# A change to a kernel

A Trainium2 kernel in Tile. Each change is traced through the code before it is run; then its result is given, and at the end why.

## The inputs

From the reference program:

~~~python
D_MODEL = 1024
BATCH = 1
SEQ = 256
DEPTH = 2
CHUNK = 64
Q_BLOCK = 128
EPS = 1e-6
MAX_OFFSET = 4096
HG_HEADS = 4
HG_DK = 128
HG_DV = 128
HG_WIDTH = HG_HEADS * HG_DV
MLA_HEADS = 8
MLA_NOPE = 64
MLA_ROPE = 32
MLA_V = 64
MLA_Q_LORA = 384
MLA_KV_LORA = 256
MLA_DQK = MLA_NOPE + MLA_ROPE
MLA_WIDTH = MLA_HEADS * MLA_V
ROPE_BASE = 10000.0
N_EXPERTS = 16
N_GROUPS = 4
EXPERTS_PER_GROUP = N_EXPERTS // N_GROUPS
TOPK_GROUPS = 1
TOP_K = 2
D_EXPERT = 512
IN_SIZES = (HG_HEADS * HG_DK,
            HG_HEADS * HG_DK,
            HG_HEADS * HG_DV,
            HG_WIDTH,
            MLA_Q_LORA,
            MLA_KV_LORA,
            MLA_ROPE,
            2 * D_MODEL)
IN_COLS = int(sum(IN_SIZES))
IN_SPLITS = tuple(int(v) for v in np.cumsum(IN_SIZES)[:-1])
GRID_W = 64
CTX_LEN = 256
N_MIXERS = 4
BLOCK = 128
WINDOW = 128
WIN_HEADS = 16
WIN_KV = 4
WIN_HD = 64
AX_HEADS = 8
AX_KV = 2
AX_HD = 128
ML_HEADS = 4
ML_DK = 128
ML_DV = 256
ML_CHUNK = 128
D_FF = 2816
def setup_inputs(seed=0):
    out = dict(first_inputs(seed))
    for name, value in second_inputs(seed + 1).items():
        if name != "x":
            out[name + "_2"] = value
    return out
def setup_inputs(seed=0):
    import zlib
    import numpy as np
    out = dict(_drawn_inputs(seed))
    spreads = {}
    factors = {'norm1_g': 3.889,
     'hg_lb_logits': 3.277,
     'hg_norm_g': 3.274,
     'q_norm_g': 3.676,
     'kv_norm_g': 5.863,
     'win_q_norm_2': 8.0,
     'win_k_norm_2': 8.0,
     'win_sink_2': 8.0}
    for name, (base, spread) in spreads.items():
        noise = np.random.default_rng([zlib.crc32(name.encode()), seed]).standard_normal(out[name].shape)
        drawn = base * np.exp(spread * noise) if base else spread * noise
        out[name] = jnp.asarray(drawn.astype(out[name].dtype))
    for name, factor in factors.items():
        out[name] = (out[name] * factor).astype(out[name].dtype)
    return out
~~~

## The kernel

This version passes the check below. Parts that the changes do not touch are left out, as marked.

~~~python
from contextlib import ExitStack, contextmanager, nullcontext
import numpy as np
import concourse.bass as bass
import concourse.tile as tile
from concourse import mybir
from concourse._compat import with_exitstack
F32 = mybir.dt.float32
F32R = mybir.dt.float32r
BF = mybir.dt.bfloat16
I32 = mybir.dt.int32
AF = mybir.ActivationFunctionType
OP = mybir.AluOpType
AX = mybir.AxisListType
PSUM = bass.MemoryType.PSUM
D = 1024
T = 256
KD = D // 128
EPS = 1e-6
NE = 16
SL = 64
# ... lines 21 to 43 left out
        at = sum(x.shape[1] for x in parts)
# ... lines 45 to 58 left out
        same = p[:, None] // m == p[None, :] // m
# ... lines 60 to 87 left out
def tile_kernel(ctx, tc, A, out, dbg=None, stop=None):
    nc = tc.nc
    uid = [0]
    def nm(p="t"):
        uid[0] += 1
        return f"{p}_{uid[0]}"
    def pool(name, bufs=1, space=None, es=ctx, side=None):
        kw = dict(name=name, bufs=bufs)
        if side:
            kw["side"] = side
        if space is not None:
            kw["space"] = space
        return es.enter_context(tc.tile_pool(reuse_waits="tile", **kw))
# ... lines 101 to 104 left out
    ring = pool("ring", bufs=6)
    def ctile(shape, dt=F32, name=None):
        n = name or nm("c")
        return const.tile(shape, dt, name=n, tag=n)
    V, S, G, PE = nc.vector, nc.scalar, nc.gpsimd, nc.tensor
# ... lines 110 to 121 left out
    def widen(es, n):
        ext = pool(nm("ringx"), n, es=es)
        rings.extend([ext] * n)
        es.callback(lambda: [rings.remove(ext) for _ in range(n)])
    def load_w(src, r0, kc, c0, n, q=None):
# ... lines 127 to 135 left out
    cst = ctile([128, _TABLES["tables"].shape[1]], name="cst")
# ... lines 137 to 140 left out
    xtok = [wtile(1, D)[:, 0] for _ in range(2)]
# ... lines 142 to 145 left out
    for i, rows in enumerate(_ROWS):
        n = sum(r for _, r in rows)
# ... lines 148 to 151 left out
    def stage_rows(i, st, queue):
        at = 0
        for name, r in _ROWS[i]:
            if ":" in name:
                base, off = name.split(":")
                flat = A[base].rearrange("l k (n p) -> (l k n) p", p=128)
                src = flat[int(off):int(off) + r]
            else:
                a = A[name]
                pat = {1: "(n p) -> n p", 2: "l (n p) -> (l n) p", 3: "l k (n p) -> (l k n) p"}[len(a.shape)]
                src = a.rearrange(pat, p=128)
            queue.dma_start(st[at:at + r], src)
            at += r
    tp_es = ExitStack()
    tp = pool("trig", 1, es=tp_es)
    first = [tp.tile([128, 128], F32, name=f"stage{i}") for i in range(2)]
    for i in range(2):
        stage_rows(i, first[i], nc.scalar)
    posi = tp.tile([128, T], I32, name="posi")
    nc.scalar.dma_start(posi, A["positions"][0:1, :].to_broadcast([128, T]))
# ... lines 172 to 180 left out
    def later_rows():
        nc.sync.dma_start(rbias, A["router_bias"][None, :].to_broadcast([128, NE]))
        nc.sync.dma_start(sink, A["win_sink_2"].to_broadcast([128, 16]))
# ... lines 184 to 187 left out
    ident = C("ident")
# ... lines 189 to 194 left out
    xT = ctile([128, KD, T], name="xT")
# ... lines 196 to 203 left out
    def sigmoid_(dst, x):
        S.activation(dst, x, AF.Exp, scale=-1.0)
        S.activation(dst, dst, AF.Ln, bias=1.0)
        S.activation(dst, dst, AF.Exp, scale=-1.0)
    flip = [0]
    def evac(dst, src):
        flip[0] ^= 1
        if flip[0]:
            V.tensor_copy(dst, src)
        else:
            S.copy(dst, src)
# ... lines 215 to 221 left out
    def put_cols(pp, i, st):
        n, c0 = stage[i]
        ps = pp.tile([128, 512], F32, name=nm("ps"), tag="ps")
        PE.transpose(ps[:, :n], st[:n], ident[:n, :n])
# ... lines 226 to 228 left out
    put_cols(par, 0, first[0])
# ... lines 230 to 233 left out
    for b, at, v in ((0, SLOTS - 1, 0), (1, SLOTS - 1, 1), (1, SLOTS + 15, 2)):
        V.tensor_copy(crep[b][:, :, at], cact[:, 8 * v:8 * v + 8])
    for t in range(2):
        for g in range(2):
            ps = par.tile([128, 512], F32, name=nm("ps"), tag="ps")
            for k in range(4):
                PE.transpose(ps[:, 128 * k:128 * k + 128], xtok[t][:, 512 * g + 128 * k:512 * g + 128 * k + 128], ident)
            evac(xT[:, 4 * g:4 * g + 4, 128 * t:128 * t + 128], ps.rearrange("p (k t) -> p k t", k=4))
    put_cols(par, 1, first[1])
# ... lines 243 to 252 left out
        V.tensor_scalar(n_, n_, 12582912.0, None, op0=OP.add)
        V.tensor_scalar(n_, n_, 12582912.0, None, op0=OP.subtract)
# ... lines 255 to 274 left out
    V.tensor_copy(identb, ident)
# ... lines 276 to 292 left out
    def ada_init(key):
        m = Obj()
        m.t = ctile([128, 2, 48], name=f"mod{key}")
        mods[key] = m
        return m
    def ada_group(key, js, P, sp):
# ... lines 299 to 304 left out
        ps = P.tile([128, 512], F32, name=nm("ps"), tag="ad")
# ... lines 306 to 311 left out
        S.copy(a, ps)
        p2 = P.tile([128, 4, 128], F32, name=nm("ps"), tag="ad")
        for b in range(4):
            PE.transpose(p2[:, b], a[:, 128 * b:128 * b + 128], ident)
# ... lines 316 to 321 left out
        done.update((key, j) for j in js)
    def mod(key, part, k, v=0):
        assert (key, 2 * part + k // 4) in done
        return mods[key].t[:, v, 8 * part + k:8 * part + k + 1]
    def gain(key, part, gname, goff, name, v=0, t=None, half=None):
# ... lines 327 to 330 left out
        ks = slice(4 * hs[0], 4 * hs[-1] + 4)
# ... lines 332 to 334 left out
    def rstd_of(sumps, n, dst):
        S.activation(dst, sumps, AF.Ln, scale=1.0 / n, bias=epsc[:dst.shape[0]])
        S.activation(dst, dst, AF.Exp, scale=-0.5)
# ... lines 338 to 343 left out
    class Stats:
        def __init__(self, pp, sq, at_once=False):
            self.ps = pp.tile([128, 512], F32, name=nm("ps"), tag="ps")
            self.sq, self.n, self.first = sq, 0, 0 if at_once else KD - 3
        def add(self, k):
# ... lines 349 to 351 left out
            after_square(S.activation(sq, xT[:, k], AF.Square))
            if 0 < n <= self.first:
                V.tensor_tensor(rnorm, rnorm, sq, OP.add)
            if n >= self.first:
                PE.matmul(self.ps[:, :T], ones, rnorm if n == self.first else sq, start=(n == self.first), stop=(n == KD - 1))
            if n == KD - 1:
                rstd_of(self.ps[:, :T], D, rnorm)
    def norm_stats(x, pp, sp, also):
        ps = pp.tile([128, 512], F32, name=nm("ps"), tag="ps")
# ... lines 361 to 365 left out
        r = sp.tile([128, T], F32, name=nm("rs"), tag="rs", bufs=1)
        rstd_of(ps[:, :T], D, r)
        return r
    def split_act(hi, lo, src, lo_eng=None):
        S.copy(hi, src)
        (lo_eng or V).tensor_tensor(lo, src, hi.bitcast(F32), OP.subtract)
    def norm_split(x, gn, sh, pp, sp, w, hh=None, hl=None, before=None, late=None, r=None):
# ... lines 373 to 381 left out
        if late is not None:
            r = norm_stats(x, pp, sp, lambda k: None)
# ... lines 384 to 393 left out
        if before is None:
            r = norm_stats(x, pp, sp, lambda k: V.tensor_scalar(w[k], x[:, k], gn[:, k:k + 1], None, op0=OP.mult))
        else:
            ps = pp.tile([128, 2, T], F32, name=nm("ps"), tag="ps")
# ... lines 398 to 404 left out
            r1 = sp.tile([128, T], F32, name=nm("r1"), tag="r1", bufs=1)
            r = sp.tile([128, T], F32, name=nm("rs"), tag="rs", bufs=1)
            rstd_of(ps[:, 0], D, r1)
            V.tensor_tensor(r, r1, r1, OP.mult)
            V.tensor_tensor(r, r, ps[:, 1], OP.mult)
            rstd_of(r, D, r)
# ... lines 411 to 421 left out
    def pair(hlp, shape):
        n = int(np.prod(shape))
        assert n <= 1024
        r = []
        for p in ("hi", "lo"):
            t = hlp.tile([128, 1024], F32R, name=nm(p), tag="hl")[:, :n]
            if len(shape) > 1:
                names = "abcd"[:len(shape)]
                t = t.rearrange("p (%s) -> p %s" % (" ".join(names), " ".join(names)), **dict(zip(names, shape)))
            r.append(t)
        return r
    def split_to(hi, lo, raw, lo_eng=None):
        S.copy(hi, raw)
        (lo_eng or V).tensor_tensor(lo, raw, hi.bitcast(F32), OP.subtract)
    def split_w(raw, hlp, kc, widths=(128, 128)):
        r, at = [], 0
# ... lines 438 to 446 left out
    def mm3(ps, wh, wl, ah, al, start, stop):
        PE.matmul(ps, wh, ah, start=start, stop=False, skip_group_check=True)
        PE.matmul(ps, wh, al, start=False, stop=False, skip_group_check=True)
        latest[0] = PE.matmul(ps, wl, ah, start=False, stop=stop, skip_group_check=True).ins
    def dense2(pp, ws, a, kc, k0=0, tag="mm"):
        ps = pp.tile([128, 2, T], F32, name=nm("mm"), tag=tag)
        for k in range(kc):
            for b, (wh, wl) in enumerate(ws):
                n = wh.shape[2]
                mm3(ps[:n, b], wh[:, k0 + k], wl[:, k0 + k], a[0](k), a[1](k), k == 0 and b == 0, k == kc - 1)
        return ps
    def dense_tok(pp, ws, hh, hl):
        ps = pp.tile([128, 2, 256], F32, name=nm("mm"), tag="mm")
        for k in range(KD):
            wh, wl = ws[k // 4]
            for t in range(2):
                ts = slice(128 * t, 128 * t + 128)
                mm3(ps[:, t], hh[:, k, ts], hl[:, k, ts], wh[:, k % 4], wl[:, k % 4], k == 0 and t == 0, k == KD - 1)
        return ps
    def weave(steps, fillers):
        fillers = list(fillers)
        for _ in steps:
# ... lines 469 to 472 left out
    def token_mix(l):
        key = (0, l)
        with ExitStack() as es:
            mix_es = ExitStack()
            sq_ = pool("tmq", 1, es=mix_es)
            half = pool("half", HALVES, es=es, side="right")
            hlp = pool("hl", 8, es=es, side="right")
            hp = pool("h", 1, es=es, side="right")
            sp_ = pool("tms", 1, es=es, side="right")
            mixing = ("z", "mk", "at", "st3", "t2", "kpe", "rq", "tb")
            bufs = {"t1": 6, "z": 6, "t2": 4, "ad": 1, "mk": 1, "at": 2, "st3": 2, "kpe": 1, "rq": 1, "tb": 1, "sm": 4}
            class SP:
                def tile(self, shape, dt, name=None, tag=None, bufs=None, bufs_=bufs):
                    tag = {"sq": "t1", "rs": "t1", "adas": "ad", "s2": "t2", "p": "t2", "pT": "t2", "adar": "sm"}.get(tag, tag)
                    return (sq_ if tag in mixing else sp_).tile(shape, dt, name=name, tag=tag, bufs=bufs_[tag])
            sp = SP()
            pp = pool("tmp", 1, PSUM, es)
            def H(shape=(128, 2, T), dt=F32):
                return half.tile(list(shape), dt, name=nm("half"), tag="half")
            class PP:
                def tile(self, shape, dt, name=None, tag=None):
                    return pp.tile(shape, dt, name=name, tag=tag, bufs={"ps": 1, "ad": 1, "mm": 3, "lv": 2, "o": 1}[tag])
            P = PP()
            cst1 = sq_.tile([128, _TABLES["tables1"].shape[1]], F32, name="cst1")
# ... lines 497 to 501 left out
            def bc2(x):
                return x[:, None, :].to_broadcast([x.shape[0], 2, T])
# ... lines 504 to 506 left out
            hl = hp.tile([128, KD, T], F32R, name="hl")
# ... lines 508 to 519 left out
            if l == 0:
                late = [H((128, 3, 128)) for _ in range(2)]
# ... lines 522 to 525 left out
            wt = [H() for _ in range(4)]
            norm_split(xT, None if l == 0 else gn1(), lambda k: mod(key, 0, k), P, sp, [wt[k // 2][:, k % 2] for k in range(KD)], hh, hl,
# ... lines 528 to 532 left out
            R = [Obj() for _ in range(2)]
# ... lines 534 to 556 left out
            def query(s):
# ... lines 558 to 570 left out
                V.tensor_tensor(kd.rearrange("p h (c t) -> p (h c) t", t=64), bl,
                                bl[:, :, 63:64].to_broadcast([128, 8, 64]), OP.subtract)
# ... lines 573 to 575 left out
            def value(s):
# ... lines 577 to 584 left out
                S.copy(r.vt, ps)
# ... lines 586 to 596 left out
            def states(s):
                r = R[s]
                ps = P.tile([128, 2, 2, 128], F32, name=nm("ps"), tag="ps")
                for t in range(2):
                    for i in range(2):
                        PE.transpose(ps[:, t, i], r.kd[:, i, 128 * t:128 * t + 128], ident)
# ... lines 603 to 606 left out
                at_ = [P.tile([128, 4, 128], F32, name=nm("lv"), tag="lv") for _ in range(2)]
                for i in range(2):
                    for c in range(3):
                        rw = slice(64 * (c % 2), 64 * (c % 2) + 64)
                        PE.matmul(at_[c % 2][:, 2 * (c // 2) + i], kdt[rw, c // 2, i], r.vt[rw, c // 2, 128 * i:128 * i + 128],
                                  start=(i == 0 and c < 2), stop=(i == 1), skip_group_check=True)
                S.copy(r.st[:, :, 0], at_[0][:, 0:2])
# ... lines 614 to 617 left out
            def decays(s):
                r = R[s]
                r.Z = []
                for m in (2, 4, 8, 16, 32, 64):
# ... lines 622 to 624 left out
                    V.tensor_tensor(zb, bb, bb[:, :, mh - 1:mh].to_broadcast([128, n, m]), OP.subtract)
# ... lines 626 to 631 left out
            def recur(s):
                r = R[s]
                po = P.tile([128, 2, T], F32, name=nm("o"), tag="o")
                for i in range(2):
                    for t in range(2):
                        ts = slice(128 * t, 128 * t + 128)
                        mk = sp.tile([128, 7, 128], F32, name=nm("mk"), tag="mk")
                        for j0, j1 in ((0, 4), (4, 7)):
                            ps = P.tile([128, 4, 128], F32, name=nm("lv"), tag="lv")
                            for j in range(j0, j1):
                                a_, b_ = (r.Z[j][:, i, ts], r.Z[j][:, i, ts]) if j < 6 else (r.kk[:, i, ts], r.q[:, i, ts])
                                PE.matmul(ps[:, j - j0], a_, b_, start=(j == j0), stop=(j == j1 - 1), skip_group_check=True)
                            V.tensor_tensor(mk[:, j0:j1], ps[:, :j1 - j0], lv[:, j0:j1], OP.mult)
                        at = sp.tile([128, 128], F32, name=nm("at"), tag="at")
                        V.tensor_reduce(at, mk.rearrange("p l t -> p t l"), axis=AX.X, op=OP.add)
                        o = po[:, i]
                        PE.matmul(o[:, ts], r.vt[:, t, 128 * i:128 * i + 128], at, start=(t == 0 and i == 0), stop=False, skip_group_check=True)
                        for c in (2 * t, 2 * t + 1):
                            if c:
                                cs = slice(64 * c, 64 * c + 64)
# ... lines 652 to 656 left out
                pn = P.tile([128, 2, T], F32, name=nm("ps"), tag="ps")
# ... lines 658 to 697 left out
                pq = P.tile([128, 2, T], F32, name=nm("ps"), tag="ps")
# ... lines 699 to 721 left out
            def keys_values():
                raw = load_w(A["w_kv_up"][l], 0, 2, 0, 1024)
                rv = raw.rearrange("p k (h d) -> p k h d", h=8)
                for s in range(2):
# ... lines 726 to 731 left out
                    for b in range(2):
                        kx = M.kx[2 * s + b] = H()
                        for r in (64, 96):
                            S.copy(kx[r:r + 32], M.kpe[r:r + 32, None, :].to_broadcast([32, 2, T]))
                        V.tensor_tensor(kx[0:64], ps[64 * b:64 * b + 64], bc2(M.rq[64 * b:64 * b + 64, 1]), OP.mult)
                pr = P.tile([128, 2, 128], F32, name=nm("ps"), tag="ps")
                for t in range(2):
                    PE.transpose(pr[:, t], M.rq[:, 1, 128 * t:128 * t + 128], ident)
# ... lines 740 to 745 left out
                for t in range(2):
                    ts = slice(128 * t, 128 * t + 128)
                    ps = P.tile([128, 512], F32, name=nm("mm"), tag="mm")
                    for k in range(2):
                        mm3(ps, ka[0](k)[:, ts], ka[1](k)[:, ts], hi[:, k], lo[:, k], k == 0, k == 1)
# ... lines 751 to 755 left out
            tiles = ((0, slice(0, 128)), (1, slice(128, 384)))
            def attend():
                for hb in range(4):
# ... lines 759 to 779 left out
                    for e in range(2):
                        hd = 2 * hb + e
                        pt = P.tile([128, 512], F32, name=nm("ps"), tag="ps")
                        for j in range(3):
                            PE.transpose(pt[:, 128 * j:128 * j + 128], pts[e][:, 128 * j:128 * j + 128], ident)
# ... lines 785 to 848 left out
            ssq = P.tile([128, 512], F32, name=nm("ps"), tag="ps")
            def squares(k):
                sq = sp.tile([128, T], F32, name=nm("sq"), tag="sq") if k else rnorm
                after_square(S.activation(sq, xT[:, k], AF.Square))
# ... lines 853 to 858 left out
                if k == KD - 1:
                    rstd_of(ssq[:, 0:2], D, rtok)
# ... lines 861 to 864 left out
            tp1 = P.tile([128, 512], F32, name=nm("ps"), tag="lv")
            PE.transpose(tp1[0:16, 0:128], g16.rearrange("p a b -> p (a b)"), ident)
            g_row = sp.tile([128, 128], F32, name=nm("grow"), tag="t1")
            V.tensor_copy(g_row[0:16], tp1[0:16, 0:128])
            tp2 = P.tile([128, 512], F32, name=nm("ps"), tag="lv")
            for q in range(4):
                PE.transpose(tp2[0:32, 16 * q:16 * q + 16], g_row[0:16].rearrange("r (c q) -> r q c", q=4)[:, q], ident[0:16, 0:16])
# ... lines 872 to 875 left out
            V.tensor_tensor(wrg, wrt, experts.gn[:, :, None].to_broadcast([128, KD, NE]), OP.mult)
            for k in range(KD):
                PE.matmul(lg[:, 64:64 + NE], mod(key, 3, k).to_broadcast([128, 128]), wrt[:, k], start=(k == 0), stop=(k == KD - 1), skip_group_check=True)
            S.copy(logit0, lg[:, 64:64 + NE])
            for n in range(4):
                ps = dense2(P, split_w(load_w(A["w_out"][l], 0, 8, 256 * n, 256), hlp, 8), mga, 8)
                for e in range(2):
                    k = 2 * n + e
                    V.scalar_tensor_tensor(xT[:, k], ps[:, e], mod(key, 2, k), xT[:, k], op0=OP.mult, op1=OP.add)
                    squares(k)
                    for t in range(2):
                        PE.matmul(lg[:, NE * t:NE * t + NE], xT[:, k, 128 * t:128 * t + 128], wrg[:, k], start=False, stop=(k == KD - 1), skip_group_check=True)
                ada(f"o{n}")
            S.copy(lgs, lg[:, 0:2 * NE].rearrange("p (t e) -> p t e", t=2))
        dump(f"x_tm{l}", xT)
        return experts
    class Experts:
        def __init__(self, l):
            self.l, self.es, self.n = l, ExitStack(), 0
# ... lines 895 to 900 left out
            self.ext = pool(nm("ringx"), 4, es=self.es)
# ... lines 902 to 905 left out
        def turns(self, es):
            widen(es, 6)
            rings.extend([self.ext] * 4)
            es.callback(lambda: [rings.remove(self.ext) for _ in range(4)])
        def spare(self):
            n = len(rings)
            for p in range(len(self.order) - 6, len(self.order)):
                if rings[p % n] is ring:
                    last = [x % n for x in range(len(self.order) - 6, len(self.order))]
                    i = next(i for i in range(n) if i not in last and rings[i] is not ring)
# ... lines 916 to 930 left out
    def moe(l, experts):
        key = (0, l)
        with ExitStack() as es:
            es.enter_context(experts.es)
            wts = experts.wts
            experts.turns(es)
            mp = pool("moe", 1, es=es)
            sp = pool("moes", 2, es=es)
            pp = pool("moep", 1, PSUM, es)
            def ps_(tag="gu", shape=(128, 512)):
                return pp.tile(list(shape), F32, name=nm("ps"), tag=tag, bufs={"gu": 2, "t": 1, "y": 1, "yT": 1}[tag])
            class PP:
                def tile(self, shape, dt, name=None, tag=None):
                    return ps_("gu")
            P = PP()
            xps = ps_("yT", (128, KD, T)).rearrange("p (t a) b -> p t (a b)", t=2)
            for k in range(KD):
                for t in range(2):
                    PE.transpose(xps[:, t, 128 * k:128 * k + 128], xT[:, k, 128 * t:128 * t + 128], ident)
# ... lines 950 to 955 left out
            V.tensor_tensor(bi, sc_, rbias[:, None, :].to_broadcast([128, 2, NE]), OP.add)
            be = sp.tile([128, 4, SL], F32, name=nm("be"), tag="heo", bufs=1).rearrange("p a b -> p (a b)")[:, 0:128].rearrange("p (n i j) -> p n i j", i=4, j=4)
# ... lines 958 to 963 left out
            def ahead(m, v):
                n = m.shape[1]
                V.tensor_tensor(m, v[:, :, :, None].to_broadcast([128, n, 4, 4]), v[:, :, None, :].to_broadcast([128, n, 4, 4]), OP.is_ge)
            def ahead_low(m, v):
                n = m.shape[1]
                for i in range(1, 4):
                    V.tensor_tensor(m[:, :, i, 0:i], v[:, :, i:i + 1].to_broadcast([128, n, i]), v[:, :, 0:i], OP.is_gt)
# ... lines 971 to 985 left out
            V.tensor_tensor(mkb.rearrange("p t (g e) -> p (t g) e", e=4), wins, ws[:, 5][:, :, None].to_broadcast([128, 8, 4]), OP.mult)
# ... lines 987 to 998 left out
            V.tensor_tensor(cmb, cmb, mx[:, 1][:, :, None].to_broadcast([128, 2, NE]), OP.mult)
            dump(f"cmb{l}", cmb)
            ht = [mp.tile([128, 2, D], F32R, name=f"ht{i}") for i in range(2)]
            slots = C("slots")
            def rows(g):
                for t in range(2):
                    sl = slice(512 * g, 512 * g + 512)
# ... lines 1006 to 1011 left out
            def gained(dst, ps, k0, n):
                for i in range(n):
                    k = k0 + i
                    if k % 2:
                        S.activation(dst[:, k], ps[:, i], AF.Identity, scale=gainp[:, 0, k:k + 1], bias=gainp[:, 1, k:k + 1])
                    else:
                        V.tensor_scalar(dst[:, k], ps[:, i], gainp[:, 0, k:k + 1], gainp[:, 1, k:k + 1], op0=OP.mult, op1=OP.add)
            def gather(dst, cols_, ks):
                for k0 in ks:
# ... lines 1021 to 1026 left out
                    gained(dst, ps.rearrange("p (k n) -> p k n", n=T), k0, 2)
            def scatter_tab(pg, e, pt, w, n=2):
                pw = sp.tile([128, 2, n, 128 // n], F32, name=nm("pw"), tag="pw", bufs=1)
                ps = ps_("t")
                for t in range(2):
                    V.tensor_scalar(pw[:, t], pg(t).bitcast(F32)[:, None, :].to_broadcast([128, n, 128 // n]), cmb[:, t, e:e + 1], None, op0=OP.mult)
                    PE.transpose(ps[:, 128 * t:128 * t + 128], pw[:, t].rearrange("p a b -> p (a b)"), ident)
                j = sp.tile([128, T], BF, name=nm("jk"), tag="jk", bufs=1)
# ... lines 1035 to 1049 left out
            def swiglu(ps, tag):
                n = ps.shape[1]
                x_ = sp.tile([128, 512], F32, name=nm("gx"), tag=tag, bufs=1)[64:128, 0:n]
# ... lines 1053 to 1055 left out
            def turn(x_, he):
                pt = ps_("t")
                for j in range(4):
                    PE.transpose(pt[:, SL * j:SL * j + SL], x_[:, 256 * (j // 2):256 * (j // 2) + 256].rearrange("p (c k) -> p k c", k=2)[:, j % 2],
                                 ident[64:128, 64:128])
                V.tensor_copy(he, pt[:, :4 * SL].rearrange("p (j s) -> p j s", j=4))
            def turn_few(x_, he, pad=False):
# ... lines 1063 to 1065 left out
                for j in range(2):
                    PE.transpose(pt[:, SL * j:SL * j + SL], x_.rearrange("p (c k) -> p k c", k=2)[:, j], ident[64:128, 64:128])
                V.tensor_copy(he[:, :, 0:SL // 2].rearrange("p (c j) s -> p j c s", c=2),
                              pt[:, :2 * SL].rearrange("p (j c s) -> p j c s", j=2, c=2))
            def cut(e, j, h):
                wd = wts[e, 1]
                return wd[h][:, j] if e == NE - 1 else wd[j // 2][:, j % 2, 512 * h:512 * h + 512]
# ... lines 1073 to 1080 left out
            def down(he, e, w, y, tag):
# ... lines 1082 to 1096 left out
            def run(steps):
                for _ in steps:
                    pass
            def scatter(y, pt):
                for i in range(2):
                    for k in range(4):
                        for h in range(2):
                            r = slice(64 * h, 64 * h + 64)
                            PE.matmul(yT[:, 4 * h + k], y[i][r, 128 * k:128 * k + 128], pt[r], start=False, stop=False, skip_group_check=True)
            def scatter_few(y, pt):
                for i in range(2):
                    for k in range(2):
                        for q in range(4):
                            r = slice(32 * q, 32 * q + 32)
                            PE.matmul(yT[:, 2 * q + k], y[i][r, 128 * k:128 * k + 128], pt[r], start=False, stop=False, skip_group_check=True)
            def beyond(e, w, level):
                at = SL if level == 1 else SL * level - SL // 2
                last = at + SL >= T
                if not last:
                    tc.mark_branch_hint_location(f"over{l}_{e}_{level}", "LikelyTaken", [mybir.EngineType.PE])
                po = sp.tile([128, 2], F32, name=nm("po"), tag="po", bufs=1)
                pg = sp.tile([128, 2, 2 * SL], F32R, name=nm("pg"), tag="pgo", bufs=1)
# ... lines 1119 to 1122 left out
                xr = sp.tile([128, 512], F32, name=nm("xr"), tag="gxo", bufs=1)
                for h in range(2):
# ... lines 1125 to 1129 left out
                    (S.copy if h else V.tensor_copy)(xr[64 * h:64 * h + 64], ps[64 * h:64 * h + 64])
                yield
                ps = ps_("t")
                for j in range(4):
                    PE.transpose(ps[:, 128 * j:128 * j + 128], xr[:, 128 * j:128 * j + 128], ident)
                xo = sp.tile([128, KD, SL], F32, name=nm("xo"), tag="xo", bufs=1)
# ... lines 1136 to 1138 left out
                ptl = sp.tile([128, T], F32R, name=nm("pto"), tag="pto", bufs=1)
                wc = sp.tile([128, 2], F32, name=nm("wc"), tag="wc", bufs=1)
# ... lines 1141 to 1147 left out
                he = sp.tile([128, 4, SL], F32, name=nm("heo"), tag="heo", bufs=1)
                (turn_few if level == 1 else turn)(x_, he)
                y = [sp.tile([128, 256], F32R, name=nm("yo"), tag=f"yo{i}", bufs=1) for i in range(2)] if level == 1 else y_
                for m in (down_few if level == 1 else down)(he, e, wc[:, 1:2], y, "gu"):
                    pass
                (scatter_few if level == 1 else scatter)(y, ptl)
                if not last:
                    with tc.If(counts[e % 4] > (at + SL // 2 if level == 1 else at + SL), label=f"over{l}_{e}_{level}"):
# ... lines 1156 to 1164 left out
            def places(g):
                lists[g] = mp.tile([128, 2, 4 * SL], F32R, name=nm("PG"), tag="PG", bufs=1)
                for t in range(2):
                    placed[0] = V.tensor_tensor(lists[g][:, t].rearrange("p (e s) -> p e s", s=SL), slots[:, None, :].to_broadcast([128, 4, SL]),
                                    pos[:, t, 4 * g:4 * g + 4, None].to_broadcast([128, 4, SL]), OP.is_equal).ins
            def features(g, ks):
                if g not in xgs:
                    xgs[g] = mp.tile([128, KD, 4 * SL], F32, name=nm("xg"), tag="b8", bufs=2)
# ... lines 1173 to 1178 left out
            for e in range(NE):
                g, j = divmod(e, 4)
                if j == 0:
                    _, counts = nc.values_load_multi_w_load_instructions(cnt[0:1, e:e + 4], min_val=0, max_val=T)
# ... lines 1183 to 1190 left out
                tc.mark_branch_hint_location(f"over{l}_{e}", "LikelyTaken", [mybir.EngineType.PE])
# ... lines 1192 to 1194 left out
                if e == 0:
                    yT = ps_("yT", (128, KD, T))
                    with tc.issue_after(m.ins):
                        for i in range(4):
                            zero = chunkb[64:128]
                            PE.matmul(yT[:, 2 * i:2 * i + 2].rearrange("p a (b c) -> p (a b) c", c=128), zero, zero[:, None, :].to_broadcast([64, 4, 128]),
                                      start=True, stop=False, skip_group_check=True)
                x_ = swiglu(ps, "gx")
                tabs[e] = (mp.tile([128, T], F32R, name=nm("PT"), tag="PT", bufs=3), sp.tile([128, 1], F32, name=nm("w2"), tag="w2", bufs=3))
                scatter_tab(lambda t: lists[g][:, t, SL * j:SL * j + SL], e, *tabs[e])
                he[e] = mp.tile([128, 4, SL], F32, name=nm("he"), tag="he", bufs=2)
# ... lines 1206 to 1209 left out
                with tc.If(counts[j] > SL, label=f"over{l}_{e}") as longer:
                    more = beyond(e, w, 1)
                    place(e - 2)
                    second((0,))
                    next(more)
                    second((1,))
                    next(more)
                    turn(x_, he[e])
                    second((2,))
                    next(more)
                    second((3,))
                    run(more)
# ... lines 1222 to 1232 left out
            if l == 0:
                nsq = [0]
                def sq():
                    nsq[0] ^= 1
                    return sp.tile([128, 512], F32, name=nm("sq"), tag="gxo" if nsq[0] else "gx", bufs=1)[:, 0:T]
                st = Stats(P, sq, True)
            pt, w = tabs[NE - 1]
            if l:
                mark = sp.tile([128, 1], F32, name=nm("mark"), tag="wp")
                with tc.issue_after(S.copy(mark, he[NE - 1][:, 0, 0:1]).ins):
                    exp_ln_tables()
                for t in range(2):
                    x2 = sp.tile([128, D], BF, name=nm("x2"), tag="gxo" if t else "gx", bufs=1)
                    rs = sp.tile([128, 2], F32, name=nm("rs"), tag="wc" if t else "po", bufs=1)
                    S.activation(x2, win_raw[t], AF.Square, accum_out=rs[:, 0:1])
                    rstd_of(rs[:, 0:1], D, rs[:, 1:2])
                    V.tensor_scalar(win_raw[t], win_raw[t], rs[:, 1:2], None, op0=OP.mult)
            for h in range(2):
                fs = slice(256 * h, 256 * h + 256)
# ... lines 1252 to 1258 left out
                for i in range(2):
                    for k in range(2):
                        for q in range(2):
                            r = slice(64 * q, 64 * q + 64)
                            m = PE.matmul(yT[:, 4 * h + 2 * q + k], y_[i][r, fs][:, 128 * k:128 * k + 128], pt[r], start=False, stop=False,
                                          skip_group_check=True)
                for k in range(4 * h, 4 * h + 4):
                    V.scalar_tensor_tensor(xT[:, k], yT[:, k], mod(key, 5, k), xT[:, k], op0=OP.mult, op1=OP.add)
# ... lines 1267 to 1273 left out
        dump(f"x_moe{l}", xT)
    win_loads = [lambda t=t: load_w(A["ctx_2"][0], 128 * t, 1, 0, D)[:, 0] for t in range(2)]
    win_loads += [lambda c=c: load_w(A["win_w_qkv_2"][0], 0, 8, c, 256) for c in (1024, 1280)]
    win_raw = []
    def win_attention(l, key):
        with ExitStack() as es:
            hlp = hlp2[0]
            wp = pool("wbig", 1, es=es)
            cst2 = wp.tile([128, _TABLES["tables2"].shape[1]], F32, name="cst2")
# ... lines 1283 to 1288 left out
            sp = pool("wsm", 2, es=es)
            pp = pool("wps", 1, PSUM, es)
            class PP:
                def tile(self, shape, dt, name=None, tag=None):
                    tag = {"ad": "ps"}.get(tag, tag)
                    return pp.tile(shape, dt, name=name, tag=tag, bufs={"ps": 3, "mm": 4, "o": 1}[tag])
            P = PP()
            hh, hl, ch, cl = (wide(t) for t in ("hh", "hl", "ch", "cl"))
            kh, kl = [wp.tile([128, 4, 2, T], F32R, name=n) for n in ("kh", "kl")]
            class Blocks:
                def __init__(self, tag):
                    self.t = [sp.tile([128, 2, T], F32, name=nm(tag), tag=tag, bufs=4) for _ in range(4)]
# ... lines 1301 to 1306 left out
            for k in range(0, KD, 2):
                ps = P.tile([128, 2, T], F32, name=nm("ps"), tag="ps")
                for i in range(2):
                    for t in range(2):
                        turned = PE.transpose(ps[:, i, 128 * t:128 * t + 128], cx[t][:, 128 * (k + i):128 * (k + i) + 128], ident)
                w_ = sp.tile([128, 2, T], F32, name=nm("cw"), tag="pTw", bufs=4)
                for i in range(2):
                    if k % 4 < CE:
                        V.tensor_scalar(w_[:, i], ps[:, i], gc[:, k + i:k + i + 1], mod(key, 0, k + i, 1), op0=OP.mult, op1=OP.add)
                    else:
                        S.activation(w_[:, i], ps[:, i], AF.Identity, scale=gc[:, k + i:k + i + 1], bias=mod(key, 0, k + i, 1))
                split_act(ch[:, k:k + 2], cl[:, k:k + 2], w_)
            h, hc = act(hh, hl), act(ch, cl)
# ... lines 1320 to 1322 left out
            wv = [pair(hlp, (4, 256)) for _ in range(2)]
# ... lines 1324 to 1327 left out
            p2 = P.tile([128, 2, T], F32, name=nm("ps"), tag="ps")
            for k in range(KD):
                sq = sp.tile([128, 2, T], F32, name=nm("sq"), tag="hs" if k % 2 else "xk")
                S.activation(sq[:, 0], xT[:, k], AF.Square)
                S.activation(sq[:, 1], xT[:, k], AF.Square, scale=fg[:, k:k + 1])
# ... lines 1333 to 1337 left out
                with tc.issue_after(turned.ins):
                    PE.matmul(p2.rearrange("p a b -> p (a b)"), ones, sq.rearrange("p a b -> p (a b)"), start=(k == PAIR), stop=(k == KD - 1))
            r1 = cosp
            rstd_of(p2[:, 0], D, r1)
            V.tensor_tensor(rnorm, r1, r1, OP.mult)
            V.tensor_tensor(rnorm, rnorm, p2[:, 1], OP.mult)
            rstd_of(rnorm, D, rnorm)
# ... lines 1345 to 1348 left out
            norm_split(xT, gn, lambda k: mod(key, 0, k), P, sp, [wx[:, k] for k in range(KD)], hh, hl, r=rnorm)
            for k in range(KD):
                V.scalar_tensor_tensor(xT[:, k], xT[:, k], col("final_g", k), cosp, op0=OP.mult, op1=OP.mult)
            dump("x_first", xT)
            cosw, sinw = C("cosw"), C("sinw")
            def bc2(x):
                return x[:, None, :].to_broadcast([128, 2, T])
# ... lines 1356 to 1365 left out
                    p2 = P.tile([128, 2, T], F32, name=nm("ps"), tag="ps")
                    PE.matmul(flat(p2), C("swap"), flat(x), start=True, stop=True)
                pn = P.tile([128, 2, T], F32, name=nm("ps"), tag="ps")
# ... lines 1369 to 1377 left out
            qs = [x.rearrange("p (a b) t -> p a b t", b=2) for x in (ch, cl)]
            def keys(c, a):
# ... lines 1380 to 1383 left out
                for p in range(2):
                    ph = slice(64 * p, 64 * p + 64)
                    for d in (p, 1 - p):
                        S.copy(kh[64 * d:64 * d + 64, p:4:2, c], x_[ph])
# ... lines 1388 to 1390 left out
            def queries(i, w):
# ... lines 1392 to 1396 left out
                for p in range(2):
                    ph, pl = slice(64 * p, 64 * p + 64), slice(64 - 64 * p, 128 - 64 * p)
                    hi = qs[g][ph, 2 * s:2 * s + 2, p]
                    S.copy(hi, x_[ph])
# ... lines 1401 to 1406 left out
            evac(vt[:, 2:4], dense_tok(P, wv, ch, cl))
# ... lines 1408 to 1419 left out
            def step(u):
# ... lines 1421 to 1423 left out
                ts = slice(128 * t, 128 * t + 128)
                sc = [P.tile([128, 512], F32, name=nm("mm"), tag="mm") for _ in range(2)]
                sm = sp.tile([128, 16], F32, name=nm("smw"), tag="smw", bufs=4)
                for e in range(2):
                    qe = qs[hb // 4][:, hb % 4, e, ts]
# ... lines 1429 to 1434 left out
                p_ = [sp.tile([128, 512], F32, name=nm("pw"), tag="pw", bufs=4) for _ in range(2)]
# ... lines 1436 to 1442 left out
                for e in range(2):
# ... lines 1444 to 1447 left out
                    pt = P.tile([128, 4, 128], F32, name=nm("ps"), tag="ps")
                    for j in range(4):
                        PE.transpose(pt[:, j], p_[e][:, 128 * j:128 * j + 128], ident)
                    pT.append(sp.tile([128, 4, 128], F32, name=nm("pTw"), tag="pTw", bufs=4))
                    if e:
                        S.copy(pT[e], pt)
# ... lines 1454 to 1460 left out
                split_act(out[0](hb)[:, ts], out[1](hb)[:, ts], po[:, 0:128])
# ... lines 1462 to 1477 left out
        dump(f"x_mix{l}", xT)
    split_ahead = []
    def split_first(raws):
        for raw in raws:
            split_ahead.append(split_w(raw, hlp2[0], 8))
    def wide(tag):
        return wide2[0].tile([128, KD, T], F32R, name=nm(tag), tag=tag)
    wide2, hlp2 = [], []
    def ffn_first(l):
        for j in range(2):
            yield load_w(A["ffn_w_up_2"][l], 0, 8, FF * j, 256)
    def conv_first():
        for j in (1, 2):
            yield load_w(A["sc_w_in_2"][0], 0, 8, 1024 * j, 256)
    def residual_dense(w_src, a, key, P, hlp, sq, then):
        a = a if callable(a[0]) else act(*a)
        st = Stats(P, sq)
        for g in range(2):
            for s in range(2):
                ws = split_w(load_w(w_src, 0, 8, 512 * g + 256 * s, 256), hlp, 8)
                if g and s:
                    then()
                ps = dense2(P, ws, a, 8)
                for e in range(2):
                    n = 4 * g + 2 * s + e
                    V.scalar_tensor_tensor(xT[:, n], ps[:, e], mod(key, 2, n), xT[:, n], op0=OP.mult, op1=OP.add)
                    st.add(n)
    def conv3(dst, y, w):
        S.activation(dst, y, AF.Copy, scale=w(1))
        V.scalar_tensor_tensor(dst[:, 1:T], y[:, 0:T - 1], w(0), dst[:, 1:T], op0=OP.mult, op1=OP.add)
        V.scalar_tensor_tensor(dst[:, 0:T - 1], y[:, 1:T], w(2), dst[:, 0:T - 1], op0=OP.mult, op1=OP.add)
    def short_conv(l, key):
        with ExitStack() as es:
            hlp = hlp2[0]
            sp = pool("ssm", 2, es=es)
            pp = pool("sps", 1, PSUM, es)
            class PP:
                def tile(self, shape, dt, name=None, tag=None):
                    tag = {"ad": "ps"}.get(tag, tag)
                    return pp.tile(shape, dt, name=name, tag=tag, bufs={"ps": 2, "mm": 6}[tag])
            P = PP()
            hh, hl, zh, zl = (wide(t) for t in ("hh", "hl", "ch", "cl"))
            gn = gain(key, 1, "norm_mix_2", 8 * l, f"gm_{l}")
            wt = [sp.tile([128, 2, T], F32, name=nm("wt"), tag=t) for t in ("y", "y", "d", "d")]
            norm_split(xT, gn, lambda k: mod(key, 0, k), P, sp, [wt[k // 2][:, k % 2] for k in range(KD)], hh, hl, r=rnorm)
            ada_fill("sc.n", P, sp)
            w_in = A["sc_w_in_2"][0]
            for g in range(2):
                for s in range(2):
                    n = 4 * g + 2 * s
                    pc, pu, pb = [dense2(P, split_ahead.pop(0) if split_ahead else split_w(load_w(w_in, 0, 8, 1024 * j + 128 * n, 256), hlp, 8),
                                         act(hh, hl), 8) for j in (1, 2, 0)]
                    y = sp.tile([128, 2, T], F32, name=nm("y"), tag="y")
                    S.copy(y, pc)
                    V.tensor_tensor(y, y, pu, OP.mult)
                    d = sp.tile([128, 2, T], F32, name=nm("d"), tag="d")
                    for e in range(2):
                        conv3(d[:, e], y[:, e], lambda tap: col("sc_conv_2", 8 * tap + n + e))
                    V.tensor_tensor(d, d, pb, OP.mult)
                    split_act(zh[:, n:n + 2], zl[:, n:n + 2], d)
            residual_dense(A["sc_w_out_2"][0], (zh, zl), key, P, hlp, lambda: sp.tile([128, 2, T], F32, name=nm("sq"), tag="y")[:, 0],
                           lambda: split_first(ffn_first(l)))
        dump(f"x_mix{l}", xT)
    def conv_ffn(l, key):
        with ExitStack() as es:
            widen(es, 2)
            more = pool("fhl", 3, es=es)
            turns = [hlp2[0]] * 12 + [more] * 3
            class HL:
                def tile(self, *a, **kw):
                    turns.append(turns.pop(0))
                    return turns[-1].tile(*a, **kw)
            hlp = HL()
            sp = pool("fsm", 2, es=es)
            pp = pool("fps", 1, PSUM, es)
# ... lines 1553 to 1577 stand in the diff
                for s in range(n4 // 2):
                    c0 = 128 * g0 + 256 * s
                    rgu = [load_w(w_up, 0, 8, FF * j + c0, 256) for j in range(2)] if c0 else [None] * 2
                    rd = load_w(w_dn, c0, 2, 0, 1024)
                    cv = []
                    for j, r in enumerate(rgu):
                        ps = dense2(P, split_w(r, hlp, 8) if c0 else split_ahead.pop(0), act(hh, hl), 8)
                        y = sp.tile([128, 2, T], F32, name=nm("y"), tag="y")
                        S.copy(y, ps)
                        d = sp.tile([128, 2, T], F32, name=nm("d"), tag=f"d{j}")
                        for e in range(2):
                            conv3(d[:, e], y[:, e], lambda tap: conv_col(l, tap, j * nb + g0 + 2 * s + e))
                        cv.append(d)
                        if j == 0:
                            V.tensor_scalar(d, d, CLAMP, None, op0=OP.max)
                            sg = sp.tile([128, 2, T], F32, name=nm("sg"), tag="sgf")
                            sigmoid_(sg, d)
                            V.tensor_tensor(d, d, sg, OP.mult)
                    V.tensor_tensor(cv[0], cv[0], cv[1], OP.mult)
                    zh = sp.tile([128, 2, T], F32R, name=nm("zh"), tag="zh")
                    zl = sp.tile([128, 2, T], F32R, name=nm("zl"), tag="zl")
                    split_act(zh, zl, cv[0])
                    wd = []
                    for k in range(2):
                        wd.append(pair(hlp, (1024,)))
# ... lines 1603 to 1618 stand in the diff
    def ada_fill(site, P, sp):
        n = PLAN.get(site, 0)
        while n and todo:
            key, j = todo.pop(0)
            m = 1
            while m < min(n, SLOTS) and todo and todo[0][0] == key:
                todo.pop(0)
                m += 1
            ada_group(key, range(j, j + m), P, sp)
            n -= m
    def finish():
        with ExitStack() as es:
            fp = pool("fin", 1, es=es)
            pp = pool("finp", 2, PSUM, es)
            o = fp.tile([128, 2, D], F32, name="o")
            for t in range(2):
                for g in range(2):
                    ps = pp.tile([128, 512], F32, name=nm("ps"), tag="ps")
                    for k in range(4):
                        PE.transpose(ps[:, 128 * k:128 * k + 128], xT[:, 4 * g + k, 128 * t:128 * t + 128], ident)
                    evac(o[:, t, 512 * g:512 * g + 512], ps)
                nc.sync.dma_start(out[0, 128 * t:128 * t + 128], o[:, t])
    for b_ in range(2):
        for l in range(2):
            ada_init((b_, l))
            todo.extend(((b_, l), j) for j in range(12))
    for l in range(2):
        experts = token_mix(l)
        moe(l, experts)
        if stop == f"moe{l}":
            return finish()
    wide2.append(pool("wide", 1))
    hlp2.append(pool("hl2", 12))
    for l in range(2):
        key = (1, l)
        (win_attention if l == 0 else short_conv)(l, key)
        if stop == f"mix{l}":
            return finish()
# ... lines 1657 to 1663 stand in the diff
        "ffn_conv_2", "ffn_w_down_2", "win_w_qkv_2", "win_q_norm_2", "win_k_norm_2", "win_sink_2", "win_w_o_2",
        "sc_w_in_2", "sc_conv_2", "sc_w_out_2"]
def kernel(**inputs):
    import concourse.bacc as _bacc
    from concourse.bass_utils import run_bass_kernel_spmd as _run
    nc = _bacc.Bacc("TRN2", target_bir_lowering=False, num_devices=1)
    arrays, aps = {}, {}
    for name in _INS + list(_TABLES):
        a = _TABLES[name] if name in _TABLES else np.ascontiguousarray(inputs[name])
        arrays[f"in_{name}_dram"] = a
        aps[name] = nc.dram_tensor(f"in_{name}_dram", a.shape, mybir.dt.from_np(a.dtype), kind="ExternalInput").ap()
    o = nc.dram_tensor("out_0_dram", (1, T, D), F32, kind="ExternalOutput").ap()
    with tile.TileContext(nc) as tc:
        tile_kernel(tc, aps, o)
    r = _run(nc, [arrays], core_ids=[0])
    return r.results[0]["out_0_dram"]
~~~

## The check

Each version is built for the chip and then run in the instruction-level simulator with its race detector on. The run must end, and the outputs must be finite and agree with the reference within bounds. A version can fail by a data race, a semaphore race, a deadlock, NaN or inf, wrong values, a read of memory that it has not written, or a refusal by the build. The simulator fills memory that was never written with NaN and refuses most reads of bytes that still belong to an earlier tile. Tile gives a tile its slot at its first write; tiles of one tag take their slots in the order in which the code first writes them, while other ready work may be reordered; a deadlock over slots is found when the kernel is built. The race detector takes semaphore waits and drains, with what follows from them, as order. Queue order serves between TensorE's matmuls and transposes, except in the row-tile case below; on another engine it does not order a compute instruction's write after an earlier compute instruction's read, whatever the distance. It also counts as data races, when nothing orders them, two engines on one PSUM bank and 32-partition quadrant, reads included; two matmuls from different row tiles of one tiling mode into one bank and quadrant; and two Pool instructions in which different Q7 cores both read or both write the same 16 partitions, the cores being counted from each operand's start partition. A wait on an engine's compute instruction covers its earlier compute instructions. Most reads of SBUF or PSUM bytes last written under another tensor's name are refused, padding included.

## Change 1, to the kernel above

~~~diff
--- before.py
+++ after.py
@@ -1553,25 +1553,44 @@
             class PP:
                 def tile(self, shape, dt, name=None, tag=None):
                     tag = {"ad": "ps"}.get(tag, tag)
-                    return pp.tile(shape, dt, name=name, tag=tag, bufs={"ps": 1, "mm": 3, "yT": 1}[tag])
+                    return pp.tile(shape, dt, name=name, tag=tag, bufs={"ps": 1, "mm": 3, "yT": 4}[tag])
             P = PP()
             hh, hl = wide("hh"), wide("hl")
+            if l:
+                xt = wide("ch").bitcast(F32).rearrange("p k t -> p (k t)").rearrange("p (t d) -> p t d", t=2)
+                row = wide("cl").bitcast(F32).rearrange("p k t -> p (k t)")[:, 0:D]
             gn = gain(key, 4, "norm_ffn_2", 8 * l, f"gf_{l}")
             wt = [sp.tile([128, 2, T], F32, name=nm("wt"), tag=t) for t in ("d0", "d0", "d1", "d1")]
             norm_split(xT, gn, lambda k: mod(key, 3, k), P, sp, [wt[k // 2][:, k % 2] for k in range(KD)], hh, hl, r=rnorm)
             ada_fill(f"ffn{l}.n", P, sp)
             w_up, w_dn = A["ffn_w_up_2"][l], A["ffn_w_down_2"][l]
-            yT = pp.tile([128, KD, T], F32, name=nm("yT"), tag="yT")
+            yq = [pp.tile([128, 512], F32, name=nm("yT"), tag=f"yT{i}") for i in range(4)]
+            yT = [yq[n // 2][:, T * (n % 2):T * (n % 2) + T] for n in range(KD)]
             first = [True] * 4
             nb = FF // 128
             def down(g, zh, zl, wd):
                 for k in range(2):
                     wdh, wdl = wd[k]
                     last = g + k == nb - 1
-                    for n in range(KD):
+                    for n in range(0 if l else KD):
                         ns = slice(128 * n, 128 * n + 128)
-                        mm3(yT[:, n], wdh[:, ns], wdl[:, ns], zh[:, k], zl[:, k], first[n // 2], last)
+                        mm3(yT[n], wdh[:, ns], wdl[:, ns], zh[:, k], zl[:, k], first[n // 2], last)
                         first[n // 2] = False
+            def down_tok(g, zh, zl, wd):
+                for t in range(2):
+                    ts = slice(128 * t, 128 * t + 128)
+                    for n in range(2):
+                        ns = slice(512 * n, 512 * n + 512)
+                        for k in range(2):
+                            wdh, wdl = wd[k]
+                            mm3(yq[2 * t + n], zh[:, k, ts], zl[:, k, ts], wdh[:, ns], wdl[:, ns], g + k == 0, g + k == nb - 1)
+            def turned(src, dst):
+                ps = P.tile([128, 512], F32, name=nm("ps"), tag="ps")
+                for k in range(4):
+                    PE.transpose(ps[:, 128 * k:128 * k + 128], src(k), ident)
+                S.copy(dst, ps)
+            if l:
+                down = down_tok
             pend = None
             for g0 in range(0, nb, 4):
                 n4 = min(4, nb - g0)
@@ -1603,16 +1622,29 @@
                         split_to(*wd[-1], rd[:, k])
                     if pend:
                         down(*pend)
+                    if l and 8 <= g0 + 2 * s < 12:
+                        t = (g0 + 2 * s - 8) // 2
+                        for g in range(2):
+                            turned(lambda k: xT[:, 4 * g + k, 128 * t:128 * t + 128], xt[:, t, 512 * g:512 * g + 512])
+                        turned(lambda k: mod(key, 5, 4 * t + k).to_broadcast([128, 128]), row[:, 512 * t:512 * t + 512])
                     pend = (g0 + 2 * s, zh, zl, wd)
                 ada_fill(f"ffn{l}.g{g0 // 4}", P, sp)
             if l == 0:
                 split_first(conv_first())
                 st = Stats(P, lambda: sp.tile([128, 2, T], F32, name=nm("sq"), tag="sgf")[:, 0], True)
             down(*pend)
-            for n in range(KD):
-                V.scalar_tensor_tensor(xT[:, n], yT[:, n], mod(key, 5, n), xT[:, n], op0=OP.mult, op1=OP.add)
+            for n in range(0 if l else KD):
+                V.scalar_tensor_tensor(xT[:, n], yT[n], mod(key, 5, n), xT[:, n], op0=OP.mult, op1=OP.add)
                 if l == 0:
                     st.add(n)
+            if l:
+                for t in range(2):
+                    for n in range(2):
+                        ns = slice(512 * n, 512 * n + 512)
+                        o = sp.tile([128, 512], F32, name=nm("o"), tag=("sgf", "y")[n])
+                        V.tensor_tensor(o, yq[2 * t + n], row[:, ns], OP.mult)
+                        V.tensor_tensor(o, o, xt[:, t, ns], OP.add)
+                        nc.sync.dma_start(out[0, 128 * t:128 * t + 128, ns], o)
         dump(f"x_ffn{l}", xT)
     todo = []
     done = set()
@@ -1657,7 +1689,6 @@
         conv_ffn(l, key)
         if stop == f"ffn{l}":
             return finish()
-    finish()
 _INS = ["x", "c", "positions", "ada_w", "ada_b", "norm1_g", "w_in", "hg_lb_logits", "hg_norm_g", "q_norm_g", "w_q_up",
         "kv_norm_g", "w_kv_up", "w_br_a", "w_br_b", "w_out", "norm2_g", "w_router", "router_bias", "w_gate", "w_up",
         "w_down", "final_g", "c_2", "ctx_2", "c_ctx_2", "ada_w_2", "ada_b_2", "norm_mix_2", "norm_ffn_2", "ffn_w_up_2",
~~~

### Trace

1. The diff in order, all inside `conv_ffn` except the last hunk.
   - `PP.tile`: the dictionary entry `"yT"` goes from 1 to 4.
   - `if l:` takes two views. `xt` is on `wide("ch")` and `row` on `wide("cl")`, both bitcast to F32.
   - The single PSUM tile `yT` `[128, 8, 256]` becomes four `[128, 512]` tiles `yq`, tags `yT0`..`yT3`. `yT` becomes a list of eight `[128, 256]` slices.
   - `down` indexes that list, and a token-major `down_tok` replaces it for l = 1.
   - `turned` transposes four blocks through tag `ps` and copies them out on ScalarE.
   - The loop calls `turned` at block indices 8 and 10.
   - The tail for l = 1 writes `out` directly through SBUF tiles on tags `sgf` and `y`.
   - The last `finish()` is removed.

2. PSUM banks. Does the new layout fit? The pool is `pool("fps", 1, PSUM, es)`. The `yq` tiles come from `pp.tile(...)` with no `bufs`, so each tag has one slot. One tile is 512 × 4 = 2048 bytes, one bank. The four take 4 banks, `mm` takes 3 and `ps` takes 1, which makes 8 of 8. The old tile was 8 × 256 × 4 = 8192 bytes, also 4 banks. The `"yT": 4` entry is never looked up, because no `P.tile` call in the printed lines passes that tag. Space closes at exactly 8.

3. The l = 0 path. `yT[n] = yq[n // 2][:, T * (n % 2):...]` puts n = 0 at columns 0..255 of bank 0 and n = 1 at 256..511 of it; n = 7 is columns 256..511 of bank 3. For g = 0, k = 0, n = 0, `first[0]` is True, so the first matmul has start set and clears that bank's bits. Then n = 1 comes with `first[0]` False and finds clear bits. The Trainium skill's PSUM page says such a matmul overwrites where the bit is clear, and the columns are disjoint. The same happens for n = 2, 4, 6. At k = 1 everything adds. The final `V.scalar_tensor_tensor(xT[:, n], yT[n], ...)` reads the same values as before. This path is intact.

4. `down_tok` arithmetic. `mm3(ps, wh, wl, ah, al)` forms wh·ah + wh·al + wl·ah. Here wh = `zh[:, k, ts]`, a `[128, 128]` stationary with FFN features on partitions and tokens as columns. The moving operand is `wdh[:, ns]`, `[128, 512]`. It comes from `rd[:, k]`, whose partitions are the same 128 FFN features (`load_w(w_dn, c0, 2, 0, 1024)` with c0 = 128·g0 + 256·s). The output is tokens by 512 model columns, exactly one bank. The terms are zh·wdh + zh·wdl + zl·wdh, the same three products. Widths of 512 already pass in `keys_values`, and 512 is the limit stated for one bank.

5. Start and stop in `down_tok`. First call, g = 0: for (t, n) = (0, 0), k = 0 gives start True on `yq[0]`, and k = 1 gives False. (0, 1) starts `yq[1]`, (1, 0) `yq[2]`, (1, 1) `yq[3]`. Each bank starts once and holds only one group, so no start clears another group's bits. Middle call, g = 10: g + k is 10 or 11, no start and no stop. Last: nb = 2816 / 128 = 22, g0 = 20, n4 = 2, s = 0, so g = 20, and k = 1 gives 21 = nb − 1, stop. Calls cover g = 0, 2, ..., 20, with the last one from `down(*pend)` after the loop. Nothing is skipped.

6. Is `down` rebound before use, and does it capture wrong loop names? `down = down_tok` stands after both definitions and before `pend = None`. The new `for g in range(2)` writes the outer local `g`, but `down_tok` has its own parameter `g`, and `pend` uses `g0 + 2 * s`. The lambdas are called inside `turned` on the spot, so late binding of `g` and `t` does no harm.

7. When do the transposes run, and over what? `8 <= g0 + 2 * s < 12` holds for g0 = 8, s = 0 (t = 0) and s = 1 (t = 1). For t = 0: `xT[:, 0..3, 0:128]` goes to `xt[:, 0, 0:512]`, `xT[:, 4..7, 0:128]` to `xt[:, 0, 512:1024]`, and modulation columns 0..3 to `row[:, 0:512]`. For t = 1 the token half 128..255 and columns 4..7 follow. All 2048 elements of `xt` and 1024 of `row` are written. Does `xT` change between here and the old use? The nearest printed writes of `xT` are in `residual_dense` before, and in the l = 0 tail; `norm_split` writes to its `w`, `hh`, `hl` arguments as called. The middle of `norm_split` is left out, but the old tail used the same `xT` as residual. The value is the same.

8. The `row` contents. The input block has value m[p] in each of its 128 columns, so its transpose has m[c] in column c on every partition. Partition = token, column = feature: the gate needed by `V.tensor_tensor(o, yq[...], row[:, ns], OP.mult)`. Is a zero-step operand legal for TensorE? The code's `mod(key, 3, k).to_broadcast([128, 128])` is a matmul stationary, and `zero[:, None, :].to_broadcast(...)` is a moving one; both encode as a step and a count. An fp32 transpose writes fp32 in PSUM, with 4 × 128 = 512 columns in one bank. Even if each transpose clears the bits, nothing accumulates in that bank.

9. Is the modulation ready at block 8? `mod` asserts `(key, 2 * part + k // 4) in done`, here (1,1) with 10, then 11. The old read stood after all `ada_fill` calls; the new one only follows `ffn1.n`, `ffn1.g0` and `ffn1.g1`. `PLAN` is left out, so the deciding line cannot be seen. If it put the last groups at `ffn1.g2` or later, the assertion would stop the build. No printed line shows this, so it remains a residual risk.

10. Slots of `ch` and `cl`. Their last tiles are `zh, zl` of `short_conv`, read by `residual_dense` as matmul operands. The new tiles get slots at their first write, the `S.copy` at block 8, and Tile makes that wait for the older readers. Those readers depend on nothing in `conv_ffn` l = 1. No later printed tile uses the tags. There is no cycle. The size is `[128, 8, 256]`, 8 KiB, already present under those tags, so SBUF does not grow.

11. Names and dtype. `xt` is written and read through one tile's bitcast view; its regrouping (k t) → (t d) with t = 2 gives d = 1024. `row` reads only 0..1023, all written. The tail therefore reads no foreign or unwritten byte. These views are never used as F32R matmul operands.

12. The `ps` tag with one slot: `turned` fills four blocks and `S.copy` empties them, then the next takes the bank. No `Stats` tile is held there for l = 1. ScalarE's read and the next TensorE write touch one bank, but release of the tile orders them. The accumulators in `yq` are in other banks and keep their bits.

13. Tail. Four `o` tiles, two on `sgf` and two on `y`, each with 2 slots of 2048 bytes, the size of the loop's tiles. The first VectorE op has one PSUM input, as the PSUM page requires at most one; the second has two SBUF inputs, both starting at partition 0. VectorE reads `yq[0]` after its stop matmul, since Tile tracks that write. TensorE may still be in `yq[1]`, a different bank. The in-place add follows the multiply as a tracked dependency, and each DMA waits for the add.

14. Output coverage. (t, n) gives rows 128t..128t+127 and columns 512n..512n+511: four disjoint parts cover 256 × 1024. With `finish()` gone, nothing else writes `out`. The old `finish` only transposed `xT`, with no norm, so the sum `xt + y·row` is the same result up to fp32 rounding. A `stop` value is not passed by `kernel`.

15. Weighing. The riskiest new access that can be traced is the write of `xt` into the `ch` slot, closed by allocation at first write behind the `residual_dense` readers; the bank count closes at 8. The only open point is the unseen `PLAN` for the moved `mod(key, 5, ...)` read, which would be a build stop. The forecast is a pass.

Verdict before the run: it passes the check (chance of passing: 87 in 100).

### Result

The version passed the check. It also gave the right result on a Trainium2 chip.

## Why change 1 passed

A near version deadlocked:

~~~text
DeadlockException: Deadlock detected!
Tile yT_4193_26341 (needed by I-26644, InstMatmult from kernel.py::448) is waiting for a slot of tag 'yT' of pool 'fps' (bufs=1); all of that tag's slots are held by yT_4192_26340.
Tile w_4300_27172 (needed by I-27173, InstDMACopy from kernel.py::128) is waiting for a slot of tag 'w' of pool 'ringx_4176' (bufs=2); all of that tag's slots are held by w_4245_26728, w_4267_26929.
Tile lo_4266_26878 (needed by I-26880, InstTensorTensor from kernel.py::435) is waiting for a slot of tag 'hl' of pool 'fhl' (bufs=3); all of that tag's slots are held by hi_4230_26630, hi_4232_26634, lo_4231_26631.
[cut]
~~~

From that version to this one:

~~~diff
--- before.py
+++ after.py
@@ -1541,8 +1541,7 @@
     def conv_ffn(l, key):
         with ExitStack() as es:
-            widen(es, 1 if l else 2)
-            n_more = 2 if l else 3
-            more = pool("fhl", n_more, es=es)
-            turns = [hlp2[0]] * 12 + [more] * n_more
+            widen(es, 2)
+            more = pool("fhl", 3, es=es)
+            turns = [hlp2[0]] * 12 + [more] * 3
             class HL:
                 def tile(self, *a, **kw):
@@ -1559,7 +1558,6 @@
             hh, hl = wide("hh"), wide("hl")
             if l:
-                lp = pool("fl", 1, es=es)
-                xt = lp.tile([128, 2, D], F32, name="xt")
-                row = lp.tile([128, D], F32, name="row")
+                xt = wide("ch").bitcast(F32).rearrange("p k t -> p (k t)").rearrange("p (t d) -> p t d", t=2)
+                row = wide("cl").bitcast(F32).rearrange("p k t -> p (k t)")[:, 0:D]
             gn = gain(key, 4, "norm_ffn_2", 8 * l, f"gf_{l}")
             wt = [sp.tile([128, 2, T], F32, name=nm("wt"), tag=t) for t in ("d0", "d0", "d1", "d1")]
@@ -1567,5 +1565,5 @@
             ada_fill(f"ffn{l}.n", P, sp)
             w_up, w_dn = A["ffn_w_up_2"][l], A["ffn_w_down_2"][l]
-            yq = [pp.tile([128, 512], F32, name=nm("yT"), tag="yT") for _ in range(4)]
+            yq = [pp.tile([128, 512], F32, name=nm("yT"), tag=f"yT{i}") for i in range(4)]
             yT = [yq[n // 2][:, T * (n % 2):T * (n % 2) + T] for n in range(KD)]
             first = [True] * 4
~~~

The four accumulators of `conv_ffn` are open together: each is started at g = 0 (by `first` for l = 0, by `g + k == 0` for l = 1), and the tail reads them only after the last `down(*pend)`. Each therefore needs its own slot. They are made by `pp.tile(...)`, not through `PP.tile`, so the entry `"yT": 4` never reaches them and the pool's default from `pool("fps", 1, PSUM, es)` applies. The line that keeps this right is `tag=f"yT{i}"`: four tags of one slot each, 4 banks, with 3 for `mm` and 1 for `ps` making 8.

The near version wrote `tag="yT") for _ in range(4)`, one tag with one slot. Its message says so: `yT_4193_26341`, needed by a matmul, waits for tag `yT` with `bufs=1`, held by `yT_4192_26340`. The first tile cannot be released before its reader in the tail, and that reader needs matmuls of later blocks. The waits on `w` and `hl` likely follow from the blocked `down`, whose operands keep their slots. The deciding rule, one tag sharing `bufs` slots, is confirmed by the message. The kernel before the change held one four-bank `yT` tile, so one slot sufficed.

The token-major sums and the gate by `row` also hold, by the chip result as well.

The trace in hindsight. The forecast was right. Step 2 decided it: "The `yq` tiles come from `pp.tile(...)` with no `bufs`, so each tag has one slot", and the recount 4 + 3 + 1 = 8 banks holds. It also saw that the `"yT": 4` entry is unused, which is the trap the near version fell into. Step 5's recount holds too: nb = 22, and g = 0, 2, ..., 20 gives 11 calls. Step 9 rested on the left-out `PLAN`; the pass settles that both modulation groups were in `done` by block 8. Step 7 rested partly on the left-out middle of `norm_split`; the result settles that the residual copied early is the right one.

To carry over. When one PSUM tile is split into several that stay open together, check which call creates them and how many slots each tag really gets: a `bufs` table in a wrapper does nothing for tiles made directly from the pool.
